# A change to a kernel

A Trainium2 kernel in raw Bass. Each change is traced through the code before it is run; then its result is given, and at the end why.

## The inputs

From the reference program:

~~~python
D_MODEL = 1024
BATCH = 1
SEQ = 512
DEPTH = 2
N_MIXERS = 4
DN_ALPHA = (2.0 * DEPTH) ** 0.25
DN_BETA = (8.0 * DEPTH) ** -0.25
LN_EPS = 1e-5
GDN_HEADS = 8
GDN_DK = D_MODEL // GDN_HEADS
GDN_DV = D_MODEL // GDN_HEADS
GDN_CONV = 4
GDN_CHUNK = 64
RET_HEADS = 4
RET_DK = D_MODEL // RET_HEADS
RET_DV = 2 * D_MODEL // RET_HEADS
RET_CHUNK = 128
RET_ROPE_BASE = 10000.0
GMLP_CHUNK = 128
GMLP_WIDTH = 2 * D_MODEL
GMLP_GROUPS = 8
SB_HEADS = 16
SB_DH = D_MODEL // SB_HEADS
SB_BLOCK = 128
FFN_HIDDEN = ((8 * D_MODEL // 3 + 255) // 256) * 256
FFN_CONV = 3
F32 = jnp.float32
DEPTH_2 = 1
HG_HEADS = 4
HG_HD = 128
HG_WIDTH = HG_HEADS * HG_HD
HG_CHUNK = 64
NSA_HEADS = 8
NSA_KV_HEADS = 2
NSA_HD = 64
NSA_GROUP = NSA_HEADS // NSA_KV_HEADS
NSA_WIDTH = NSA_HEADS * NSA_HD
NSA_KV_WIDTH = NSA_KV_HEADS * NSA_HD
N_BRANCH = 3
CMP_BLOCK = 32
CMP_STRIDE = 16
CMP_HIDDEN = 256
SLC_BLOCK = 64
SLC_TOPK = 16
SLC_Q_CHUNK = 64
WIN = 512
WIN_Q_BLOCK = 128
ROPE_DIM = NSA_HD // 4
def setup_inputs(seed=0):
    out = dict(first_inputs(seed))
    for name, value in second_inputs(seed + 1).items():
        if name != "x":
            out[name + "_2"] = value
    return out
def setup_inputs(seed=0):
    import zlib
    import numpy as np
    out = dict(_drawn_inputs(seed))
    spreads = {}
    factors = {'cond_b': 8.0,
     'ada_b': 4.429,
     'ffn_conv_b': 8.0,
     'gdn_norm_w': 8.0,
     'norm1_g_2': 6.833,
     'hg_norm_g_2': 22.073,
     'q_norm_g_2': 93.804,
     'k_norm_g_2': 30.593,
     'pe_cmp_2': 200.0,
     'norm2_g_2': 20.198,
     'conv_b_2': 20.775}
    for name, (base, spread) in spreads.items():
        noise = np.random.default_rng([zlib.crc32(name.encode()), seed]).standard_normal(out[name].shape)
        drawn = base * np.exp(spread * noise) if base else spread * noise
        out[name] = __import__('jax').numpy.asarray(drawn.astype(out[name].dtype))
    for name, factor in factors.items():
        out[name] = (out[name] * factor).astype(out[name].dtype)
    return out
~~~

## The kernel

This version passes the check below. Parts that the changes do not touch are left out, as marked.

~~~python
from contextlib import ExitStack
import numpy as np
import concourse.bass as bass
from concourse import mybir
ACT = mybir.ActivationFunctionType
ALU = mybir.AluOpType
F32 = mybir.dt.float32
I32 = mybir.dt.int32
AX = mybir.AxisListType.X
P = 128
D = 1024
T = 512
KC = D // P
NT = T // P
TH = T // 2
# ... lines 16 to 19 left out
FC = FF // P
# ... lines 21 to 35 left out
        self.n, self.plan, self.engine = 0, plan, engine
    def tick(self, *name):
        self.n += 1
        if name:
            self.plan[(self.engine, *name)] = self.n
        return 1
    def mark(self, *name):
        self.plan[(self.engine, *name)] = self.n
# ... lines 44 to 74 left out
def program(nc, dr, out, plan):
    loads = load_order()
    load_at = {key: n for n, key in enumerate(loads)}
    with ExitStack() as ctx:
# ... lines 79 to 82 left out
        B = [ctx.enter_context(nc.psum_tensor(f"bank{i}", [P, 512], F32)) for i in range(8)]
        B4 = [b[:, :].rearrange("p (i c) -> p i c", c=P) for b in B]
        pe_done, act_done, dve_done, pool_done = (sem(n) for n in ("pe_done", "act_done", "dve_done", "pool_done"))
# ... lines 86 to 101 left out
        PE, AC, DV, PO = (Steps(plan, e) for e in ("pe", "act", "dve", "pool"))
        DONE = {"pe": pe_done, "act": act_done, "dve": dve_done, "pool": pool_done}
        def at(*name):
            return plan.get(name, 1)
        ring = sb("ring", [P, SLOTS, SLOT])
        XT = sb("XT", [P, KC, T])
        HT = sb("HT", [P, KC, T])
# ... lines 109 to 113 left out
        ones = sb("ones", [P, 4, P])
# ... lines 115 to 127 left out
        comb_v = sb("comb_v", [P, 4, KC])
        weigh = sb("weigh", [P, 4, KC])
        weigh_sums = sb("weigh_sums", [P, 4])
# ... lines 131 to 142 left out
        def begin(eng, me, stage):
            n = stages.index(stage) if stage in stages else (stages.append(stage) or len(stages) - 1)
            if n and eng is not None:
                for other, steps in (("pe", PE), ("act", AC), ("dve", DV), ("pool", PO)):
                    v = plan.get((other, "end", stages[n - 1]), 0)
                    if v:
                        eng.wait_ge(DONE[other], v)
# ... lines 150 to 157 left out
        def units(pe, key, kc=KC, width=P):
            v = slot_of(pe, key)
            n = min(SLOT // (kc * width), 4)
            return v[:, 0:n * kc * width].rearrange("p (u k n) -> p u k n", u=n, k=kc)
# ... lines 162 to 168 left out
        def ada_rows(b):
            return acc_of(1, 4 * b + (3 if b < 2 else 1)).rearrange("p u c -> p (u c)")
# ... lines 171 to 177 stand in the diff
                acc = acc_of(i, 4 * b + g).rearrange("p u c -> p (u c)")
                last = nc.tensor.matmul(ada_bank(b)[32 * g:32 * g + 32, :], ones[:, 0, 0:32], acc, start=True, stop=True)
            last.then_inc(pe_done, PE.tick("ada_sums", i, b))
        def act_ada_rows(act, i, b):
            act.wait_ge(pe_done, at("pe", "ada_sums", i, b))
            nc.scalar.activation(ada_rows(b), ada_bank(b)[:, :], ACT.Copy).then_inc(act_done, AC.tick("ada_rows", i, b))
# ... lines 184 to 207 left out
        before, bias1 = small[:, 56:64], small[:, 48:56]
# ... lines 209 to 266 left out
        def dve_first(dve):
# ... lines 268 to 276 left out
            def modulated(n):
                nc.vector.tensor_scalar(HT[:, n, :], XT[:, n, :], mod1[:, 0, 8 + n:9 + n], mod[:, 0, n:n + 1], ALU.mult, ALU.add)\
                    .then_inc(dve_done, DV.tick("gdn", "input", n))
# ... lines 280 to 297 left out
        def dve_ada(dve, i, l, k0=0, k1=KC):
# ... lines 299 to 312 left out
            acc = acc_of(i, l)
# ... lines 314 to 324 left out
        squares = [region(19456 + n * T, T) for n in range(2)]
        rstd = region(18944, T)
        mean2 = region(18432, T)
        x_sum, sq_sum = mean2, rstd
        SECOND = "down1"
        G_ONE, G_TWO, G_SQ = 3, 1, 0
        sum_gx, sum_bx, sum_gq = region(17536, T), sel[:, 0:4, :].rearrange("p i c -> p (i c)"), region(12800, T)
        second, second_b, mean = region(0, T), region(T, T), region(2 * T, T)
# ... lines 333 to 425 left out
        def act_mix_out(act):
            tag, norm, keep = "mix_out", "norm5", up_hooks(act, 2)
            begin(act, "act", tag)
            def square(c, n):
                cols = HALVES[c]
                act.wait_ge(dve_done, at("dve", tag, "res", c, n))
                if n >= 2:
                    act.wait_ge(dve_done, at("dve", tag, "sq_sum", c, max(n - 2, 1)))
                nc.scalar.activation(squares[n % 2][:, cols], XT[:, n, cols], ACT.Square).then_inc(act_done, AC.tick(tag, "square", c, n))
            def root(c):
                cols = HALVES[c]
                act.wait_ge(pe_done, at("pe", tag, "sums", c))
                act_rsqrt(act, rstd[:, cols], B[3][:, cols], 5).then_inc(act_done, AC.tick(norm, "rstd", c))
# ... lines 439 to 471 left out
        def dve_mix_out(dve):
            tag, norm = "mix_out", "norm5"
            begin(dve, "dve", tag)
            first, second = dve_weights(dve, 2, 0)
# ... lines 476 to 483 left out
            def normed(c, n):
# ... lines 485 to 510 left out
        def pe_sums(pe, tag, last_chunk, has_mean, has_squares=True):
# ... lines 512 to 525 left out
        def pe_half_sums(pe, tag, c):
# ... lines 527 to 538 left out
        def act_residual(act, tag, order):
            begin(act, "act", tag)
            for m, n in enumerate(order):
                act.wait_ge(dve_done, at("dve", tag, "res", n))
                if m >= 2:
                    act.wait_ge(dve_done, at("dve", tag, "sq_sum", max(m - 2, 1)))
                nc.scalar.activation(squares[m % 2], XT[:, n, :], ACT.Square).then_inc(act_done, AC.tick(tag, "square", m))
            AC.mark("end", tag)
# ... lines 547 to 565 stand in the diff
            if j in (2, 3):
                return wab[:, 4 * (j - 2):4 * (j - 2) + 4, :].rearrange("p k c -> p (k c)")
            return up_m1[j % 2]
        def pe_up(pe, i):
            tag, norm = f"up{i}", ("norm0", "norm2", "norm5")[i]
# ... lines 571 to 638 left out
        def pe_down(pe, i, has_mean, has_squares=True):
# ... lines 640 to 648 left out
            for p in range(KC // 2):
# ... lines 650 to 673 left out
                def m5():
# ... lines 675 to 681 stand in the diff
                if p:
                    pe.wait_ge(dve_done, at("dve", tag, "U2", p - 1))
                product(p, "M6", B[6][:, 0:TH], dn_S2, lambda k: dn_T2[:, k, :], True, ((0, (tag, "T2")),) if p == 0 else ())
# ... lines 685 to 703 stand in the diff
            def square(m):
                act.wait_ge(dve_done, at("dve", tag, "res", ORDER[m]))
                if m >= 2:
                    act.wait_ge(dve_done, at("dve", tag, "sq_sum", max(m - 2, 1)))
                nc.scalar.activation(squares[m % 2], XT[:, ORDER[m], :], ACT.Square).then_inc(act_done, AC.tick(tag, "square", m))
            for p in range(KC // 2):
# ... lines 710 to 716 left out
                    act.wait_ge(dve_done, at("dve", tag, "U2", p - 1))
# ... lines 718 to 726 stand in the diff
            wa, wb = (ring[:, load_at[("down", i, 2 * p + n)] % SLOTS, 0:FC * P].rearrange("p (k n) -> p k n", n=P) for n in range(2))
# ... lines 728 to 737 left out
            def first():
                sum_1()
                sum_3()
            def second():
# ... lines 742 to 753 left out
        def dve_down(dve, i, gate, mi, has_mean, has_squares=True):
# ... lines 755 to 757 left out
            weighted = tag == SECOND
# ... lines 759 to 774 left out
            for p in range(KC // 2):
# ... lines 776 to 779 left out
                if has_squares and p:
# ... lines 781 to 783 left out
                    if weighted:
                        dve_weighted_square(dve, 2 * p - 1)
                    dve_square_sum(dve, tag, 2 * p - 1)
                dve.wait_ge(pe_done, at("pe", tag, "M2", p))
                if p == 0 and i < 2:
                    dve.wait_ge(pool_done, at("pool", ("norm0", "norm2")[i], "affine"))
                add(a, 0, Bg[:, 0:TH], g, ("c11", p))
# ... lines 791 to 797 stand in the diff
                    dve.wait_ge(pe_done, at("pe", tag, "M4", p))
                    add(b, 0, Bx[:, 0:TH], g)
# ... lines 800 to 819 stand in the diff
                nc.vector.tensor_tensor(up_t, Bg[:, TH:T], up_m7, ALU.add).then_inc(dve_done, DV.tick(tag, "t", p))
# ... lines 821 to 834 left out
                add(b, 2, up_U2.rearrange("p (a t) -> p a t", a=1).to_broadcast([P, 2, TH]), g, ("res", b))
                add(a, 1, up_U2, g)
# ... lines 837 to 855 stand in the diff
        ffn_u = region(FC * T + 2 * T, 2, T)
# ... lines 857 to 862 left out
        ORDER = (1, 0, 3, 2, 5, 4, 7, 6)
# ... lines 864 to 891 left out
        def dve_second_weights(dve):
            g, b = lnp[:, 3, :, 0], lnp[:, 3, :, 1]
            nc.vector.tensor_tensor(weigh[:, G_SQ, :], g, g, ALU.mult).then_inc(dve_done, DV.tick())
            nc.vector.scalar_tensor_tensor(out=weigh[:, G_TWO, :], in0=g, scalar=2.0, in1=b, op0=ALU.mult, op1=ALU.mult).then_inc(dve_done, DV.tick())
            nc.vector.tensor_tensor(weigh[:, 2, :], b, b, ALU.mult).then_inc(dve_done, DV.tick())
            dve.wait_ge(dve_done, DV.n)
            nc.vector.tensor_scalar(weigh[:, G_ONE, :], weigh[:, G_SQ, :], 2.0, None, ALU.mult).then_inc(dve_done, DV.tick())
# ... lines 899 to 922 stand in the diff
            nc.vector.tensor_tensor(x_sum[:, cols], x_sum[:, cols], XT[:, n, cols], ALU.add).then_inc(dve_done, DV.tick(tag, "x_sum", KC - 2, c))
        def dve_half_sq_sum(dve, tag, c):
            cols = HALVES[c]
            dve.wait_ge(act_done, at("act", tag, "square", KC - 2, c))
            dve.wait_ge(dve_done, at("dve", tag, "sq_sum", KC - 3))
            nc.vector.tensor_tensor(sq_sum[:, cols], sq_sum[:, cols], squares[(KC - 2) % 2][:, cols], ALU.add)\
                .then_inc(dve_done, DV.tick(tag, "sq_sum", KC - 2, c))
# ... lines 930 to 932 left out
        def dve_half_var(dve, tag, c):
            cols = HALVES[c]
            dve.wait_ge(act_done, at("act", tag, "mean2", c))
            nc.vector.tensor_tensor(rstd[:, cols], B[2 + c][:, TH:T], mean2[:, cols], ALU.subtract).then_inc(dve_done, DV.tick())
            dve.wait_ge(dve_done, DV.n)
            nc.vector.tensor_scalar(rstd[:, cols], rstd[:, cols], 0.0, None, ALU.max).then_inc(dve_done, DV.tick(tag, "var", c))
        def dve_half_centre(dve, tag, c, n):
            x = XT[:, n:n + 2, HALVES[c]]
            mean_ = B[2 + c][:, 0:TH].rearrange("p (a t) -> p a t", a=1).to_broadcast([P, 2, TH])
            nc.vector.tensor_tensor(x, x, mean_, ALU.subtract).then_inc(dve_done, DV.tick(tag, "centred", c, n))
        def dve_half_normed(dve, tag, c, n):
            x = XT[:, n:n + 2, HALVES[c]]
            wide = rstd[:, HALVES[c]].rearrange("p (a t) -> p a t", a=1).to_broadcast([P, 2, TH])
            dve.wait_ge(act_done, at("act", tag, "rstd", c))
            dve.wait_ge(dve_done, at("dve", tag, "centred", c, n))
            nc.vector.tensor_tensor(x, x, wide, ALU.mult).then_inc(dve_done, DV.tick(tag, "normed", c, n))
            DV.mark(tag, "normed", c, n + 1)
        def dve_left_norm(dve, tag, part):
            if part == 0:
                dve_half_var(dve, tag, 0)
            for n in (4 * part, 4 * part + 2):
                dve_half_centre(dve, tag, 0, n)
            for n in (4 * part, 4 * part + 2):
                dve_half_normed(dve, tag, 0, n)
# ... lines 957 to 964 left out
        def act_split_norm(act, tag, stats, kept, hooks):
            begin(None, None, tag)
            a, b = ORDER[KC - 1], ORDER[KC - 2]
            def square(m, c, name, n):
                act.wait_ge(dve_done, at("dve", stats, name, n))
                act.wait_ge(dve_done, at("dve", stats, "sq_sum", m - 2))
                nc.scalar.activation(squares[m % 2][:, HALVES[c]], XT[:, ORDER[m], HALVES[c]], ACT.Square)\
                    .then_inc(act_done, AC.tick(stats, "square", m, c))
# ... lines 973 to 975 left out
            def root(c):
                act.wait_ge(dve_done, at("dve", tag, "var", c))
                act_rsqrt(act, rstd[:, HALVES[c]], rstd[:, HALVES[c]], 4).then_inc(act_done, AC.tick(tag, "rstd", c))
            def modulated(c, n):
                cols = HALVES[c]
                act.wait_ge(dve_done, at("dve", tag, "normed", c, n))
# ... lines 982 to 989 stand in the diff
                modulated(0, n)
            square(KC - 2, 1, "res", b)
            square(KC - 1, 1, "res", a)
            AC.mark("end", stats)
            for n in range(4, KC):
                modulated(0, n)
# ... lines 996 to 1004 left out
        def dve_combine(dve, which, i, sc, sh, scaled):
# ... lines 1006 to 1017 left out
        def dve_layer_norm(dve, tag, stats, which, i, sc, sh, scaled):
# ... lines 1019 to 1024 left out
                nc.vector.tensor_scalar(rstd[:, cols], rstd[:, cols], 0.0, None, ALU.max).then_inc(dve_done, DV.tick(tag, "var", c))
# ... lines 1026 to 1029 left out
            def centre(part):
                c, n0, n1 = part
                x = XT[:, n0:n1, HALVES[c]]
                nc.vector.tensor_tensor(x, x, wide(B[2], part), ALU.subtract).then_inc(dve_done, DV.tick(tag, "centred", c, n0))
            centre(parts[0])
            centre(parts[1])
            for m, part in enumerate(parts):
                c, n0, n1 = part
                x = XT[:, n0:n1, HALVES[c]]
                if n0 == 0:
                    dve.wait_ge(act_done, at("act", tag, "rstd", c))
                dve.wait_ge(dve_done, at("dve", tag, "centred", c, n0))
                nc.vector.tensor_tensor(x, x, wide(rstd, part), ALU.mult).then_inc(dve_done, DV.tick(tag, "normed", c, n0))
                if n1 == n0 + 2:
                    DV.mark(tag, "normed", c, n0 + 1)
# ... lines 1045 to 1104 stand in the diff
            DV.mark("end", "norm4")
        def act_root_tables():
            nc.scalar.preload_act_table_set("natural_log_exp_and_others")
        def act_rsqrt(act, out_, src, eps):
            nc.scalar.activation(out_, src, ACT.Ln, bias=gvec[:, eps:eps + 1]).then_inc(act_done, AC.tick())
            act.wait_ge(act_done, AC.n)
            return nc.scalar.activation(out_, out_, ACT.Exp, scale=-0.5)
        def act_layer_norm(act, tag, stats, hooks):
# ... lines 1113 to 1120 left out
            for c, cols in enumerate(HALVES):
                for n in range(KC):
                    act.wait_ge(dve_done, at("dve", tag, "normed", c, n))
                    nc.scalar.activation(HT[:, n, cols], XT[:, n, cols], ACT.Identity, bias=comb_v[:, 1, n:n + 1], scale=comb_v[:, 0, n:n + 1])\
                        .then_inc(act_done, AC.tick(tag, READY[c], n))
                    if (c, n) in hooks:
                        hooks[(c, n)]()
# ... lines 1128 to 1148 stand in the diff
            for n in range(KC):
                pool.wait_ge(act_done, at("act", tag, after, n))
                nc.gpsimd.tensor_scalar(XT[:, n, :], XT[:, n, :], comb_v[:, 2, n:n + 1], comb_v[:, 3, n:n + 1], ALU.mult, ALU.add)\
                    .then_inc(pool_done, PO.tick(tag, "affine", n))
            PO.mark(tag, "affine")
# ... lines 1154 to 1163 stand in the diff
            for j in range(1, width):
                dve.wait_ge(dve_done, DV.n)
# ... lines 1166 to 1170 left out
        def dve_weights(dve, i, j):
# ... lines 1172 to 1177 left out
            def first():
                dve.wait_ge(ring_full[n % SLOTS], landed(n))
                if j >= 2:
                    dve.wait_ge(pe_done, at("pe", tag, "M3", j - 2))
                nc.vector.tensor_tensor(S1, A21, A22, ALU.add).then_inc(dve_done, DV.tick(tag, "S1", j))
                nc.vector.tensor_tensor(A21, A11, A21, ALU.subtract).then_inc(dve_done, DV.tick(tag, "S3", j))
            def second():
# ... lines 1185 to 1204 left out
        def dve_up(dve, i):
            tag, norm = f"up{i}", ("norm0", "norm2", "norm5")[i]
# ... lines 1207 to 1239 left out
            def ada(j, half):
                first_blocks = {1: (0, 0, 2), 2: (0, 2, 5), 3: (0, 5, 8), 7: (1, 0, 4), 8: (1, 4, 8)}
                step = 2 * j + half - 1
# ... lines 1243 to 1248 left out
            for j in range(FC + 1):
                if j < FC:
                    Bg, Bx = up_bank(j), B[2 + j % 2]
                    first, second = dve_weights(dve, i, min(j + 1, FC - 1))
# ... lines 1253 to 2272 left out
            def square(m):
                act.wait_ge(dve_done, at("dve", "ret_out", "res", ORDER[m]))
                if m >= 2:
                    act.wait_ge(dve_done, at("dve", "ret_out", "sq_sum", max(m - 2, 1)))
                nc.scalar.activation(squares[m % 2], XT[:, ORDER[m], :], ACT.Square).then_inc(act_done, AC.tick("ret_out", "square", m))
# ... lines 2278 to 2411 left out
        def pe_ret(pe):
# ... lines 2413 to 2502 left out
            for h in range(RH):
                X = 4 - 4 * (h % 2)
# ... lines 2505 to 2531 left out
        def dve_ret(dve):
# ... lines 2533 to 2573 left out
            def rope(h, parts=(0, 2)):
                X = 4 - 4 * (h % 2)
# ... lines 2576 to 2586 left out
            def centred(h):
                X = 4 - 4 * (h % 2)
# ... lines 2589 to 2622 left out
            for h in range(RH):
                X = 4 - 4 * (h % 2)
# ... lines 2625 to 2705 left out
        def act_ret(act):
# ... lines 2707 to 2718 left out
            def root(h):
                act_root_tables()
                act.wait_ge(pe_done, at("pe", "ret", "var", h))
                act_rsqrt(act, R["rs"], B[5 - 4 * (h % 2)][:, :], 5).then_inc(act_done, AC.tick("ret", "std", h))
            keep("M7", "qk", 0, None)
            for h in range(RH):
                X, Y = 4 - 4 * (h % 2), 4 * (h % 2)
# ... lines 2726 to 2770 left out
        UNITS = [("f", 0), ("q", 0), ("g", 0), ("n", 0), ("f", 1)] + [("i", x) for x in range(4)] + [("q", 1), ("g", 1), ("n", 1)]
        UNITS += [(kind, x) for x in (2, 3) for kind in "fqgn"] + [(kind, x) for kind in "cv" for x in range(4)]
        FRONT = 3
        AHEAD = 5 * KC
        HG_SLOTS = 18
        FILL_TO = [96, 132, 168, KC * len(UNITS)]
        def fill_to(h, s):
# ... lines 2778 to 2796 stand in the diff
                elif kind == "v":
                    w = slot_of(pe, key)[:, 0:KC * 280].rearrange("p (k n) -> p k n", k=KC)
                    last = nc.tensor.matmul(bank[:, 0:280], HT[:, k, x * P:(x + 1) * P], w[:, k, :], start=(k == 0), stop=(k == KC - 1))
                else:
                    w = units(pe, key)
# ... lines 2802 to 2838 left out
            nc.vector.tensor_scalar(KH[:, h, :], KH[:, h, :], e1[:, h:h + 1], None, ALU.mult).then_inc(dve_done, DV.tick("mix", "f", h))
# ... lines 2840 to 2842 left out
            nc.vector.tensor_tensor_scan(NXT_B[:, h, :], hreset, BH[:, h, :], 0.0, ALU.mult, ALU.add).then_inc(dve_done, DV.tick("mix", "scan", h))
# ... lines 2844 to 2869 left out
        def dve_mix_front(dve):
            def step(ins):
# ... lines 2872 to 2899 left out
        def tiles(v):
# ... lines 2901 to 2907 stand in the diff
                    if kind == "diag":
                        pe.wait_ge(pool_done, at("pool", "hg", "k", h, t))
# ... lines 2910 to 3360 left out
        def dve_nsa(dve):
            begin(dve, "dve", "nsa")
            def step(ins):
# ... lines 3364 to 3431 left out
            def normed(n):
# ... lines 3433 to 3491 left out
        def _(pe):
# ... lines 3493 to 3500 left out
            begin(None, None, "norm1"); PE.mark("end", "norm1")
            pe_ret(pe)
            pe_ret_out(pe)
# ... lines 3504 to 3515 stand in the diff
            begin(None, None, "norm5")
# ... lines 3517 to 3670 left out
    last = np.arange(NCMP) * CS + CB - 1
# ... lines 3672 to 3695 left out
def layout(x):
    f = np.float32
    t = tables()
    A = {}
# ... lines 3700 to 3764 left out
def kernel(**inputs):
    import concourse.bacc as bacc
    from concourse.bass_utils import run_bass_kernel_spmd
    A, W = layout({k: np.asarray(v) for k, v in inputs.items()})
# ... lines 3769 to 3782 left out
~~~

## The check

Each version is built for the chip and then run in the instruction-level simulator with its race detector on. The run must end, and the outputs must be finite and agree with the reference within bounds. A version can fail by a data race, a semaphore race, a deadlock, NaN or inf, wrong values, a read of memory that it has not written, or a refusal by the build. The simulator fills memory that was never written with NaN and refuses most reads of bytes that still belong to an earlier tile.

## Change 1, to the kernel above

~~~diff
--- before.py
+++ after.py
@@ -171,7 +171,7 @@
         def ada_bank(b):
             return B[6] if b < 2 else B[1]
         def ada_turned(i, b):
-            return B4[7] if b < 2 else B4[2] if i == 1 else B4[5]
+            return B4[7] if b < 2 else B4[2]
         def pe_ada_sums(pe, i, b):
             for g in range(4):
                 pe.wait_ge(dve_done, at("dve", "ada", i, 4 * b + g))
@@ -547,19 +547,24 @@
         def pe_keep_clock(pe, n):
             for _ in range(n):
                 nc.tensor.matmul(B[6][:, 0:P], ident[:, :], ident[:, :], start=True, stop=True)
-        def pe_weighted_sums(pe):
-            pe.wait_ge(dve_done, at("dve", SECOND, "weights"))
-            nc.tensor.matmul(B[5][:, 0:3], ones[:, 1, :], weigh_sums[:, 0:3], start=True, stop=True).then_inc(pe_done, PE.tick("norm3", "constants"))
-            pe.wait_ge(dve_done, at("dve", SECOND, "gx", ORDER[-1]))
-            nc.tensor.matmul(B[4][:, :], ones[:, 1, :], sum_gx, start=True, stop=True).then_inc(pe_done, PE.tick("norm3", "gx"))
-            pe.wait_ge(dve_done, at("dve", SECOND, "gq", KC - 1))
-            nc.tensor.matmul(B[0][:, :], ones[:, 1, :], sum_gq, start=True, stop=True).then_inc(pe_done, PE.tick("norm3", "gq"))
-            pe.wait_ge(dve_done, at("dve", SECOND, "bx", ORDER[-1]))
-            nc.tensor.matmul(B[7][:, :], ones[:, 1, :], sum_bx, start=True, stop=True).then_inc(pe_done, PE.tick("norm3", "bx"))
+        def pe_weighted_sums(pe, c):
+            cols = HALVES[c]
+            if c == 0:
+                pe.wait_ge(dve_done, at("dve", SECOND, "weights"))
+                pe.wait_ge(dve_done, at("dve", SECOND, "res", ORDER[KC - 3]))
+                nc.tensor.matmul(B[4][:, TH:TH + 3], ones[:, 1, :], weigh_sums[:, 0:3], start=True, stop=True)
+            else:
+                pe.wait_ge(dve_done, at("dve", "norm3", "square", 0))
+            pe.wait_ge(dve_done, at("dve", SECOND, "gx", c))
+            nc.tensor.matmul(B[0][:, 0:TH], ones[:, 1, :], sum_gx[:, cols], start=True, stop=True)
+            pe.wait_ge(dve_done, at("dve", SECOND, "bx", c))
+            nc.tensor.matmul(B[4][:, 0:TH], ones[:, 1, :], sum_bx[:, cols], start=True, stop=True)
+            pe.wait_ge(dve_done, at("dve", SECOND, "gq", c))
+            nc.tensor.matmul(B[0][:, TH:T], ones[:, 1, :], sum_gq[:, cols], start=True, stop=True).then_inc(pe_done, PE.tick("norm3", "weighted", c))
         HALVES = (slice(0, TH), slice(TH, T))
         READY = ("left", "modulated")
         def wait_input(pe, norm, k):
-            pe.wait_ge(act_done, at("act", norm, "modulated" if norm == "norm4" else "left", k))
+            pe.wait_ge(act_done, at("act", norm, "left", k))
         def up_bank(j):
             return B[2 + j] if j in (2, 3) else B[j % 2]
         def up_kept(j):
@@ -675,7 +680,7 @@
                     pe.wait_ge(dve_done, at("dve", tag, "S1", p))
                     pe.wait_ge(dve_done, at("dve", tag, "c11", p))
                     product(p, "M5", Bg[:, TH:T], dn_S1, lambda k: dn_T1[:, k, :], True)
-                left_first = i == 0 and p == KC // 2 - 1
+                left_first = i < 2 and p == KC // 2 - 1
                 if not left_first:
                     m5()
                 pe.wait_ge(dve_done, at("dve", tag, "S2", p))
@@ -685,19 +690,16 @@
                 if left_first:
                     m5()
                     pe_half_sums(pe, tag, 0)
+                    if i:
+                        pe_weighted_sums(pe, 0)
                 if p == 0:
                     pe.wait_ge(act_done, at("act", tag, "m7", p))
                     m4()
                 pe.wait_ge(dve_done, at("dve", tag, "t", p))
                 pe.wait_ge(dve_done, at("dve", tag, "S4", p))
                 product(p, "M3", Bg[:, TH:T], dn_S4, lambda k: hidden[:, KH2 + k, TH:T], False)
-            if i == 0:
-                return
-            pe_sums(pe, tag, ORDER[-1], has_mean, has_squares)
-            if tag == SECOND:
-                pe_weighted_sums(pe)
-                pe_ada_sums(pe, i + 1, 2)
-                pe_keep_clock(pe, 9)
+            if i == 2:
+                pe_sums(pe, tag, ORDER[-1], has_mean, has_squares)
         def act_down(act, i, has_squares=True):
             tag = f"down{i}"
             begin(None, None, tag)
@@ -718,9 +720,6 @@
                 nc.scalar.activation(up_m1[0], B[p % 2][:, 0:TH], ACT.Copy).then_inc(act_done, AC.tick(tag, "m1", p))
                 act.wait_ge(pe_done, at("pe", tag, "M7", p))
                 nc.scalar.activation(up_m7, B[4 + p % 2][:, 0:TH], ACT.Copy).then_inc(act_done, AC.tick(tag, "m7", p))
-            if has_squares and i:
-                square(KC - 2)
-                square(KC - 1)
             AC.mark("end", tag)
         def down_weights(dve, i, p):
             tag = f"down{i}"
@@ -791,7 +790,15 @@
                 if p == 0:
                     down_weights(dve, i, 0)[1]()
                     dve_tokens(dve, i, 2)
-                if i == 0 and p == KC // 2 - 1:
+                if i < 2 and p == KC // 2 - 1:
+                    if weighted:
+                        dve_combine(dve, 3, 2, None, None, False)
+                        dve_combine(dve, 4, 2, 8, 0, None)
+                        dve_weighted(dve, "gx", a, 0)
+                        dve_weighted(dve, "bx", a, 0)
+                        dve_weighted_square(dve, KC - 1, 0)
+                    else:
+                        dve_combine(dve, 1, 1, 8, 0, True)
                     dve.wait_ge(pe_done, at("pe", tag, "M6", p))
                     dve.wait_ge(act_done, at("act", tag, "m1", p))
                     nc.vector.tensor_tensor(up_U2, B[6][:, 0:TH], up_m1[0], ALU.add).then_inc(dve_done, DV.tick(tag, "U2", p))
@@ -800,20 +807,36 @@
                     dve.wait_ge(dve_done, DV.n)
                     add(b, 0, up_U2, g, ("left", b))
                     dve_half_taken(dve, tag, 0)
+                    if weighted:
+                        dve_weighted(dve, "gx", b, 0)
+                        DV.mark(tag, "gx", 0)
+                        dve_weighted(dve, "bx", b, 0)
+                        DV.mark(tag, "bx", 0)
+                        dve_weighted_square(dve, KC - 2, 0)
+                        DV.mark(tag, "gq", 0)
                     add(b, 1, up_U2, g)
                     add(a, 1, up_U2, g)
-                    dve_combine(dve, 1, 1, 8, 0, True)
                     dve.wait_ge(pe_done, at("pe", tag, "M5", p))
                     dve.wait_ge(act_done, at("act", tag, "m7", p))
                     nc.vector.tensor_tensor(up_t, Bg[:, TH:T], up_m7, ALU.add).then_inc(dve_done, DV.tick(tag, "t", p))
                     dve.wait_ge(dve_done, at("dve", tag, "t", p))
                     add(b, 1, up_t, g, ("res", b))
                     dve_half_x_sum(dve, tag, 1)
-                    dve_left_norm(dve, "norm1", 0)
+                    if weighted:
+                        dve_weighted(dve, "gx", b, 1)
+                        dve_weighted(dve, "bx", b, 1)
+                        dve_second_chain(dve, 0)
+                        dve_half_centre(dve, "norm3", 0, 0)
+                        dve_half_normed(dve, "norm3", 0, 0)
+                        dve_first_affine(dve, 0)
+                        dve_second_scaled(dve, 0, 0)
+                    else:
+                        dve_left_norm(dve, "norm1", 0)
                     dve.wait_ge(pe_done, at("pe", tag, "M3", p))
                     dve.wait_ge(dve_done, DV.n)
                     add(a, 1, Bg[:, TH:T], g, ("res", a))
-                    dve_half_sq_sum(dve, tag, 1)
+                    if not weighted:
+                        dve_half_sq_sum(dve, tag, 1)
                     break
                 dve.wait_ge(pe_done, at("pe", tag, "M5", p))
                 dve.wait_ge(act_done, at("act", tag, "m7", p))
@@ -837,19 +860,14 @@
                 taken(b)
                 if has_squares and p == KC // 2 - 1:
                     dve_square_sum(dve, tag, KC - 2)
-                if weighted:
-                    dve_weighted(dve, "gx", b)
                 dve.wait_ge(pe_done, at("pe", tag, "M3", p))
                 dve.wait_ge(dve_done, DV.n)
                 add(a, 1, Bg[:, TH:T], g, ("res", a))
                 taken(a)
                 if weighted:
-                    dve_weighted(dve, "gx", a)
-                    if p == KC // 2 - 1:
-                        dve_weighted_square(dve, KC - 2)
-                        dve_weighted_square(dve, KC - 1)
-                    dve_weighted(dve, "bx", b)
-                    dve_weighted(dve, "bx", a)
+                    for n in (b, a):
+                        dve_weighted(dve, "gx", n)
+                        dve_weighted(dve, "bx", n)
             DV.mark("end", tag)
         hidden = region(0, FC, T)
         ffn_y = region(FC * T, 2, T)
@@ -899,24 +917,26 @@
             nc.vector.reduce_sum(weigh_sums[:, 0:3], weigh[:, 0:3, :], AX).then_inc(dve_done, DV.tick(SECOND, "weights"))
             dve.wait_ge(dve_done, DV.n)
             dve.wait_ge(pe_done, at("pe", "ada_columns", 2, 1))
-        def dve_weighted(dve, name, n):
-            acc, c = (sum_gx, G_ONE) if name == "gx" else (sum_bx, G_TWO)
+        def dve_weighted(dve, name, n, c=2):
+            acc, g = (sum_gx, G_ONE) if name == "gx" else (sum_bx, G_TWO)
+            cols = (slice(0, TH), slice(TH, T), slice(0, T))[c]
             dve.wait_ge(dve_done, DV.n)
             if n == ORDER[0]:
-                ins = nc.vector.tensor_scalar(acc, XT[:, n, :], weigh[:, c, n:n + 1], None, ALU.mult)
+                ins = nc.vector.tensor_scalar(acc, XT[:, n, :], weigh[:, g, n:n + 1], None, ALU.mult)
             else:
-                ins = nc.vector.scalar_tensor_tensor(out=acc, in0=XT[:, n, :], scalar=weigh[:, c, n:n + 1], in1=acc, op0=ALU.mult, op1=ALU.add)
-            ins.then_inc(dve_done, DV.tick(SECOND, name, n))
-        def dve_weighted_square(dve, m):
-            n = ORDER[m]
-            dve.wait_ge(act_done, at("act", SECOND, "square", m))
+                ins = nc.vector.scalar_tensor_tensor(out=acc[:, cols], in0=XT[:, n, cols], scalar=weigh[:, g, n:n + 1], in1=acc[:, cols],
+                                                     op0=ALU.mult, op1=ALU.add)
+            ins.then_inc(dve_done, DV.tick())
+        def dve_weighted_square(dve, m, c=2):
+            n, cols = ORDER[m], (slice(0, TH), slice(TH, T), slice(0, T))[c]
+            dve.wait_ge(act_done, at("act", SECOND, "square", m) if c == 2 else at("act", SECOND, "square", m, c))
             if m == 0:
                 ins = nc.vector.tensor_scalar(sum_gq, squares[0], weigh[:, G_SQ, n:n + 1], None, ALU.mult)
             else:
                 dve.wait_ge(dve_done, DV.n)
-                ins = nc.vector.scalar_tensor_tensor(out=sum_gq, in0=squares[m % 2], scalar=weigh[:, G_SQ, n:n + 1], in1=sum_gq,
-                                                     op0=ALU.mult, op1=ALU.add)
-            ins.then_inc(dve_done, DV.tick(SECOND, "gq", m))
+                ins = nc.vector.scalar_tensor_tensor(out=sum_gq[:, cols], in0=squares[m % 2][:, cols], scalar=weigh[:, G_SQ, n:n + 1],
+                                                     in1=sum_gq[:, cols], op0=ALU.mult, op1=ALU.add)
+            ins.then_inc(dve_done, DV.tick())
         def dve_half_x_sum(dve, tag, c):
             cols, n = HALVES[c], ORDER[KC - 2]
             dve.wait_ge(dve_done, DV.n)
@@ -982,8 +1002,8 @@
                 nc.scalar.activation(HT[:, n, cols], XT[:, n, cols], ACT.Identity, bias=comb_v[:, 1, n:n + 1], scale=comb_v[:, 0, n:n + 1])\
                     .then_inc(act_done, AC.tick(tag, READY[c], n))
             act_root_tables()
+            square(KC - 1, 0, "c11", KC // 2 - 1)
             square(KC - 2, 0, "left", b)
-            square(KC - 1, 0, "c11", KC // 2 - 1)
             statistic(0)
             root(0)
             for n in range(4):
@@ -1045,60 +1065,79 @@
                 if m + 2 < len(parts):
                     centre(parts[m + 2])
             DV.mark("end", tag)
-        def dve_two_norms(dve):
-            begin(None, None, "norm3")
-            dve_combine(dve, 3, 2, None, None, False)
-            dve_combine(dve, 4, 2, 8, 0, None)
-            dve.wait_ge(act_done, at("act", "norm3", "mean2"))
-            nc.vector.tensor_tensor(rstd, B[3][:, :], mean2, ALU.subtract).then_inc(dve_done, DV.tick())
-            dve.wait_ge(dve_done, DV.n)
-            nc.vector.tensor_scalar(rstd, rstd, 0.0, None, ALU.max).then_inc(dve_done, DV.tick("norm3", "var"))
-            dve.wait_ge(pe_done, at("pe", "norm3", "constants"))
-            nc.vector.tensor_copy(weigh_sums[:, 0:3], B[5][:, 0:3]).then_inc(dve_done, DV.tick("norm3", "constants"))
-            dve.wait_ge(dve_done, DV.n)
-            dve.wait_ge(pe_done, at("pe", "norm3", "gx"))
-            dve.wait_ge(act_done, at("act", "norm3", "mean"))
-            nc.vector.scalar_tensor_tensor(out=second, in0=mean, scalar=weigh_sums[:, 0:1], in1=B[4][:, :], op0=ALU.mult, op1=ALU.subtract)\
+        def dve_second_chain(dve, c):
+            cols = HALVES[c]
+            v, vb, m, r = second[:, cols], second_b[:, cols], mean[:, cols], rstd[:, cols]
+            dve.wait_ge(act_done, at("act", "norm3", "mean", c))
+            dve_half_var(dve, "norm3", c)
+            dve.wait_ge(pe_done, at("pe", "norm3", "weighted", c))
+            if c == 0:
+                nc.vector.tensor_copy(weigh_sums[:, 0:3], B[4][:, TH:TH + 3]).then_inc(dve_done, DV.tick())
+                dve.wait_ge(dve_done, DV.n)
+            nc.vector.scalar_tensor_tensor(out=v, in0=m, scalar=weigh_sums[:, 0:1], in1=B[0][:, 0:TH], op0=ALU.mult, op1=ALU.subtract)\
+                .then_inc(dve_done, DV.tick())
+            nc.vector.scalar_tensor_tensor(out=vb, in0=m, scalar=weigh_sums[:, 1:2], in1=B[4][:, 0:TH], op0=ALU.mult, op1=ALU.subtract)\
                 .then_inc(dve_done, DV.tick())
             dve.wait_ge(dve_done, DV.n)
-            nc.vector.tensor_tensor(second, second, mean, ALU.mult).then_inc(dve_done, DV.tick())
+            nc.vector.tensor_tensor(v, v, m, ALU.mult).then_inc(dve_done, DV.tick())
             dve.wait_ge(dve_done, DV.n)
-            dve.wait_ge(pe_done, at("pe", "norm3", "gq"))
-            nc.vector.tensor_tensor(second, second, B[0][:, :], ALU.add).then_inc(dve_done, DV.tick())
-            dve.wait_ge(pe_done, at("pe", "norm3", "bx"))
-            nc.vector.scalar_tensor_tensor(out=second_b, in0=mean, scalar=weigh_sums[:, 1:2], in1=B[7][:, :], op0=ALU.mult, op1=ALU.subtract)\
+            nc.vector.tensor_tensor(v, v, B[0][:, TH:T], ALU.add).then_inc(dve_done, DV.tick())
+            dve.wait_ge(act_done, at("act", "norm3", "rstd", c))
+            dve.wait_ge(dve_done, DV.n)
+            nc.vector.tensor_tensor(v, v, r, ALU.mult).then_inc(dve_done, DV.tick())
+            dve.wait_ge(dve_done, DV.n)
+            nc.vector.tensor_tensor(v, v, vb, ALU.subtract).then_inc(dve_done, DV.tick())
+            dve.wait_ge(dve_done, DV.n)
+            nc.vector.tensor_tensor(v, v, r, ALU.mult).then_inc(dve_done, DV.tick())
+            dve.wait_ge(dve_done, DV.n)
+            nc.vector.tensor_scalar(v, v, weigh_sums[:, 2:3], 0.0, ALU.add, ALU.max).then_inc(dve_done, DV.tick("norm3", "square", c))
+        def dve_first_affine(dve, c):
+            cols = HALVES[c]
+            dve.wait_ge(dve_done, DV.n)
+            nc.vector.tensor_scalar(XT[:, 0, cols], XT[:, 0, cols], comb_v[:, 2, 0:1], comb_v[:, 3, 0:1], ALU.mult, ALU.add)\
                 .then_inc(dve_done, DV.tick())
-            dve.wait_ge(act_done, at("act", "norm3", "rstd"))
             dve.wait_ge(dve_done, DV.n)
-            nc.vector.tensor_tensor(second, second, rstd, ALU.mult).then_inc(dve_done, DV.tick())
-            dve.wait_ge(dve_done, DV.n)
-            nc.vector.tensor_tensor(second, second, second_b, ALU.subtract).then_inc(dve_done, DV.tick())
-            dve.wait_ge(dve_done, DV.n)
-            nc.vector.tensor_tensor(second, second, rstd, ALU.mult).then_inc(dve_done, DV.tick())
-            dve.wait_ge(dve_done, DV.n)
-            nc.vector.tensor_scalar(second, second, weigh_sums[:, 2:3], 0.0, ALU.add, ALU.max).then_inc(dve_done, DV.tick("norm3", "square"))
-            def centre(n):
-                nc.vector.tensor_tensor(XT[:, n, :], XT[:, n, :], B[2][:, :], ALU.subtract).then_inc(dve_done, DV.tick("norm3", "centred", n))
-            def norm(n):
-                dve.wait_ge(dve_done, at("dve", "norm3", "centred", n))
-                nc.vector.tensor_tensor(XT[:, n, :], XT[:, n, :], rstd, ALU.mult).then_inc(dve_done, DV.tick("norm3", "normed", n))
-            def scale(n):
-                if n:
-                    dve.wait_ge(pool_done, at("pool", "norm3", "affine", n))
-                nc.vector.scalar_tensor_tensor(out=HT[:, n, :], in0=XT[:, n, :], scalar=comb_v[:, 0, n:n + 1], in1=second,
-                                               op0=ALU.mult, op1=ALU.mult).then_inc(dve_done, DV.tick("norm4", "normed", n))
-            centre(0)
-            norm(0)
-            dve.wait_ge(dve_done, DV.n)
-            nc.vector.tensor_scalar(XT[:, 0, :], XT[:, 0, :], comb_v[:, 2, 0:1], comb_v[:, 3, 0:1], ALU.mult, ALU.add).then_inc(dve_done, DV.tick())
-            centre(1)
-            norm(1)
-            dve.wait_ge(act_done, at("act", "norm4", "rstd"))
-            for n in range(KC):
-                scale(n)
-                if n + 2 < KC:
-                    centre(n + 2)
-                    norm(n + 2)
+        def dve_second_scaled(dve, c, n):
+            cols = HALVES[c]
+            dve.wait_ge(act_done, at("act", "norm4", "rstd", c))
+            if n:
+                dve.wait_ge(pool_done, at("pool", "norm3", "affine", c, n))
+            nc.vector.scalar_tensor_tensor(out=HT[:, n, cols], in0=XT[:, n, cols], scalar=comb_v[:, 0, n:n + 1], in1=second[:, cols],
+                                           op0=ALU.mult, op1=ALU.mult).then_inc(dve_done, DV.tick("norm4", "normed", c, n))
+        def dve_two_norms(dve):
+            a, b = ORDER[KC - 1], ORDER[KC - 2]
+            begin(None, None, "norm3")
+            dve_half_centre(dve, "norm3", 0, 2)
+            dve_half_normed(dve, "norm3", 0, 2)
+            dve_second_scaled(dve, 0, 1)
+            dve_half_sq_sum(dve, SECOND, 1)
+            dve_weighted_square(dve, KC - 2, 1)
+            dve_second_scaled(dve, 0, 2)
+            dve_half_centre(dve, "norm3", 0, 4)
+            dve_half_normed(dve, "norm3", 0, 4)
+            dve_weighted(dve, "gx", a, 1)
+            DV.mark(SECOND, "gx", 1)
+            dve_second_scaled(dve, 0, 3)
+            dve_weighted(dve, "bx", a, 1)
+            DV.mark(SECOND, "bx", 1)
+            dve_weighted_square(dve, KC - 1, 1)
+            DV.mark(SECOND, "gq", 1)
+            dve_second_scaled(dve, 0, 4)
+            dve_half_centre(dve, "norm3", 0, 6)
+            dve_half_normed(dve, "norm3", 0, 6)
+            for n in range(5, KC):
+                dve_second_scaled(dve, 0, n)
+            dve_second_chain(dve, 1)
+            dve_half_centre(dve, "norm3", 1, 0)
+            dve_half_normed(dve, "norm3", 1, 0)
+            dve_first_affine(dve, 1)
+            dve_second_scaled(dve, 1, 0)
+            for n in range(2, KC, 2):
+                dve_half_centre(dve, "norm3", 1, n)
+                dve_half_normed(dve, "norm3", 1, n)
+                dve_second_scaled(dve, 1, n - 1)
+                dve_second_scaled(dve, 1, n)
+            dve_second_scaled(dve, 1, KC - 1)
             dve_ada_columns(dve, 2, 2)
             DV.mark("end", "norm3")
             begin(None, None, "norm4")
@@ -1128,21 +1167,45 @@
             AC.mark("end", tag)
         def act_two_norms(act, stats):
             begin(None, None, "norm3")
+            a, b = ORDER[KC - 1], ORDER[KC - 2]
+            def square(m, c, name, n):
+                act.wait_ge(dve_done, at("dve", stats, name, n))
+                act.wait_ge(dve_done, at("dve", stats, "sq_sum", m - 2))
+                nc.scalar.activation(squares[m % 2][:, HALVES[c]], XT[:, ORDER[m], HALVES[c]], ACT.Square)\
+                    .then_inc(act_done, AC.tick(stats, "square", m, c))
+            def first(c):
+                cols = HALVES[c]
+                act.wait_ge(pe_done, at("pe", stats, "sums", c))
+                nc.scalar.activation(mean2[:, cols], B[2 + c][:, 0:TH], ACT.Square).then_inc(act_done, AC.tick("norm3", "mean2", c))
+                nc.scalar.activation(mean[:, cols], B[2 + c][:, 0:TH], ACT.Copy).then_inc(act_done, AC.tick("norm3", "mean", c))
+                act.wait_ge(dve_done, at("dve", "norm3", "var", c))
+                act_rsqrt(act, rstd[:, cols], rstd[:, cols], 4).then_inc(act_done, AC.tick("norm3", "rstd", c))
+            def root(c):
+                cols = HALVES[c]
+                act.wait_ge(dve_done, at("dve", "norm3", "square", c))
+                act_rsqrt(act, second[:, cols], second[:, cols], 5).then_inc(act_done, AC.tick("norm4", "rstd", c))
+            def modulated(c, n):
+                cols = HALVES[c]
+                act.wait_ge(dve_done, at("dve", "norm4", "normed", c, n))
+                nc.scalar.activation(HT[:, n, cols], HT[:, n, cols], ACT.Identity, bias=comb_v[:, 1, n:n + 1])\
+                    .then_inc(act_done, AC.tick("norm4", READY[c], n))
             act_root_tables()
-            act.wait_ge(pe_done, at("pe", stats, "sums", KC - 1))
-            nc.scalar.activation(mean2, B[2][:, :], ACT.Square).then_inc(act_done, AC.tick("norm3", "mean2"))
-            nc.scalar.activation(mean, B[2][:, :], ACT.Copy).then_inc(act_done, AC.tick("norm3", "mean"))
-            act.wait_ge(dve_done, at("dve", "norm3", "var"))
-            act_rsqrt(act, rstd, rstd, 4).then_inc(act_done, AC.tick("norm3", "rstd"))
+            square(KC - 1, 0, "c11", KC // 2 - 1)
+            square(KC - 2, 0, "left", b)
+            first(0)
+            square(KC - 2, 1, "res", b)
+            root(0)
+            modulated(0, 0)
+            square(KC - 1, 1, "res", a)
+            for n in range(1, KC):
+                modulated(0, n)
+            first(1)
             act_ada_rows(act, 2, 2)
             AC.mark("end", "norm3")
             begin(None, None, "norm4")
-            act.wait_ge(dve_done, at("dve", "norm3", "square"))
-            act_rsqrt(act, second, second, 5).then_inc(act_done, AC.tick("norm4", "rstd"))
+            root(1)
             for n in range(KC):
-                act.wait_ge(dve_done, at("dve", "norm4", "normed", n))
-                nc.scalar.activation(HT[:, n, :], HT[:, n, :], ACT.Identity, bias=comb_v[:, 1, n:n + 1])\
-                    .then_inc(act_done, AC.tick("norm4", "modulated", n))
+                modulated(1, n)
             AC.mark("end", "norm4")
         def pool_layer_norm(pool, tag, after="modulated"):
             begin(None, None, tag)
@@ -1154,10 +1217,11 @@
             PO.mark("end", tag)
         def pool_two_norms(pool):
             begin(None, None, "norm3")
-            for n in range(1, KC):
-                pool.wait_ge(dve_done, at("dve", "norm3", "normed", n))
-                nc.gpsimd.tensor_scalar(XT[:, n, :], XT[:, n, :], comb_v[:, 2, n:n + 1], comb_v[:, 3, n:n + 1], ALU.mult, ALU.add)\
-                    .then_inc(pool_done, PO.tick("norm3", "affine", n))
+            for c, cols in enumerate(HALVES):
+                for n in range(1, KC):
+                    pool.wait_ge(dve_done, at("dve", "norm3", "normed", c, n))
+                    nc.gpsimd.tensor_scalar(XT[:, n, cols], XT[:, n, cols], comb_v[:, 2, n:n + 1], comb_v[:, 3, n:n + 1], ALU.mult, ALU.add)\
+                        .then_inc(pool_done, PO.tick("norm3", "affine", c, n))
             PO.mark("end", "norm3")
         def conv(dve, out_, src, taps, width):
             nc.vector.tensor_scalar(out_, src[:, :], taps(width - 1), None, ALU.mult).then_inc(dve_done, DV.tick())
@@ -2778,19 +2842,26 @@
             first = FILL_TO[h - 1] if h else AHEAD
             return first + (FILL_TO[h] - first) * (s + 1) // HG_SLOTS
         def unit_bank(c):
-            return B[(6, 7, 4, 3)[c] if c < 4 else 6 + c % 2]
+            return B[(6, 7, 5, 3)[c] if c < 4 else 6 + c % 2]
         def units_done(h, s):
             return fill_to(h, s) // KC
+        def pe_front(pe, c, k0, k1):
+            cols = HALVES[c]
+            w = units(pe, ("mix", 0))
+            for k in range(k0, k1):
+                pe.wait_ge(act_done, at("act", "norm4", READY[c], k))
+                for u in range(FRONT):
+                    last = nc.tensor.matmul(unit_bank(u)[:, cols], w[:, "qfgn".index(UNITS[u][0]), k, :], HT[:, k, cols], start=(k == 0), stop=(k == KC - 1))
+                    if c and k == KC - 1:
+                        last.then_inc(pe_done, PE.tick("mix", "unit", u))
         def pe_fill(pe, steps, n):
             for step in range(steps[0], n):
-                c, k = (step % FRONT, step // FRONT) if step < FRONT * KC else (step // KC, step % KC)
+                c, k = step // KC, step % KC
                 kind, x = UNITS[c]
                 bank = unit_bank(c)
                 key = {"i": ("mix_hi", 0), "c": ("mix_c", 0), "v": ("mix_v", 0)}.get(kind, ("mix", x))
                 if k == 0 and c >= 4:
                     pe.wait_ge(act_done, at("act", "mix", "unit", 0 if c == 4 else c - 2))
-                if c == 0:
-                    wait_input(pe, "norm4", k)
                 if kind == "i":
                     w = slot_of(pe, key).rearrange("p (k n) -> p k n", k=KC)
                     last = nc.tensor.matmul(bank[:, :], HT[:, k, x * P:(x + 1) * P], w[:, k, :], start=(k == 0), stop=(k == KC - 1))
@@ -2901,7 +2972,7 @@
             return v.rearrange("p (i c) -> p i c", c=P)
         def pe_hg(pe):
             begin(None, None, "mix")
-            steps = [0]
+            steps = [FRONT * KC]
             pe_fill(pe, steps, AHEAD)
             for h in range(HH):
                 for t, (kind, x) in enumerate(TASKS):
@@ -3504,12 +3575,18 @@
             begin(None, None, "norm2"); PE.mark("end", "norm2")
             pe_up(pe, 1)
             pe_down(pe, 1, True)
-            begin(None, None, "norm3"); PE.mark("end", "norm3")
+            begin(None, None, "norm3")
+            pe_keep_clock(pe, 8)
+            pe_front(pe, 0, 0, 5)
+            pe_half_sums(pe, "down1", 1)
+            pe_weighted_sums(pe, 1)
+            pe_ada_sums(pe, 2, 2)
+            PE.mark("end", "norm3")
             begin(None, None, "norm4")
-            pe.wait_ge(dve_done, at("dve", "norm3", "constants"))
+            pe_front(pe, 0, 5, KC)
             pe_ada_columns(pe, 2, 2)
             PE.mark("end", "norm4")
-            pe_keep_clock(pe, 30)
+            pe_front(pe, 1, 0, KC)
             pe_hg(pe)
             pe_nsa(pe)
             pe_mix_out(pe)
~~~

### Trace

1. The hunks in order.
   - `ada_turned` puts b >= 2 in `B4[2]` always.
   - `pe_weighted_sums` is cut into halves on B[0] and B[4]; `wait_input` always waits for `left`.
   - `pe_down` takes the `left_first` order for i < 2 and calls `pe_sums` only for i == 2.
   - `act_down` loses its last two squares.
   - `dve_down` gets a weighted branch at p = 3 with marks gx/bx/gq 0.
   - `dve_weighted` and `dve_weighted_square` take a half c.
   - `act_split_norm` swaps its first two squares.
   - `dve_two_norms` is rewritten with `dve_second_chain`, `dve_first_affine` and `dve_second_scaled`.
   - The ACT and Pool two-norm code is halved.
   - `unit_bank(2)` moves from B[4] to B[5]; `pe_front` runs units 0..2 by half; `steps` starts at 24.

2. Does `ada_turned` in B[2] meet the mean still in B[2]? The mean of half 0 is `B[2][:, 0:TH]`, read by `dve_half_centre` for c = 0. `act_ada_rows(act, 2, 2)` follows `first(1)`, which waits for `("norm3","var",1)`. DVE issues that after the last half-0 centre (n = 6). The lines of `pe_ada_columns` are left out, but they consume those rows. PE also waits for `left` 7 first, and that follows the same centre.

3. Weighted banks, half 0. For p = 2 the act copies read B[0] (m1) and B[4] (m7). PE waits for `res` of ORDER[5] = 4, the end of p = 2 on DVE, before writing B[4]. For p = 3 the copies use B[1] and B[5]. Constants land at `B[4][:, 256:259]`. The later `start=True` at 0:256 clears bits, not data, as the Trainium skill's PSUM page says. The copy out waits for `weighted 0`. Half 1 waits for `("norm3","square",0)`, which is after every DVE read of B[0] and B[4] for half 0. This holds.

4. Is there a cycle at p = 3? DVE waits for act `square 7,0`, which needs `c11` of p = 3 (already issued) and sq_sum 5 (top of p = 3). ACT reaches it after copying m7, which needs M7 on PE. M7's line is left out; nothing printed makes it depend on U2 of p = 3. Next DVE needs act `square 6,0`, which needs `left 7`, issued by then. PE then sees gx, bx and gq of half 0, all before `t`, and goes on to M3. `dve_second_chain(0)` needs sums 0, mean 0, weighted 0 and rstd 0, none of which needs M3. `root(0)` follows act `square(6,1,"res",7)`, and `res 7` precedes the chain. No cycle is visible.

5. Storage overlap: `second`, `second_b` and `mean` lie over hidden chunks 0, 1 and 2. M3 for p = 3 still reads `hidden[:, KH2 + k, TH:T]`. FC = 22 and KH2 would be 11, so those are chunks 11..21. Chunks 0..2 are free once sums 0 completes behind the earlier matmuls, since matmuls complete in program order.

6. Now the DVE tail of p = 3, run by hand for c = 0: `dve_second_chain(0)`, `dve_half_centre(..., 0, 0)`, `dve_half_normed(..., 0, 0)`, `dve_first_affine(0)`, `dve_second_scaled(0, 0)`. Say the affine gets tick A.
   - `dve_half_centre` writes XT chunks 0 and 1, left.
   - `dve_half_normed` waits for act rstd and for `centred`, then multiplies.
   - `dve_first_affine` waits for `DV.n` = A-1, then writes `XT[:, 0, 0:256]` and increments to A.
   - `dve_second_scaled` waits for `("act","norm4","rstd",0)`. With n = 0 the `if n:` pool wait is skipped. It then reads `in0=XT[:, 0, 0:256]`.

7. Does the rstd wait imply tick A? `root(0)` waits for `("dve","norm3","square",0)`, the last tick of `dve_second_chain`, issued before centre, normed and affine. So act rstd can be complete with dve_done below A. No Pool instruction touches chunk 0, as Pool loops from n = 1. Thus neither the rstd wait nor a Pool wait covers A between the affine's write and the scale's read.

8. Could the engine's own order cover it? The Trainium skill's VectorE page states that the DRAIN does not make a same-engine read-after-write safe: with no semaphore between two consecutive ops, the tail of the previous output was read stale. The removed code differed. After the affine it issued `centre(1)` and `norm(1)`, and `norm(1)` waited for `centred 1`, a tick above the affine's, before `scale(0)`. That cover went away with the block.

9. The same pair occurs for c = 1: `dve_first_affine(dve, 1)` is followed at once by `dve_second_scaled(dve, 1, 0)`, whose only wait is norm4 rstd 1, again released by `square 1` from before the affine. The pair is in both halves.

10. Other n: `dve_second_scaled(0, 1)` waits for pool affine 0,1, which follows `normed 0,1`, marked by `dve_half_normed`. Chunks 1..7 are covered in both halves, and so is the act read of HT through `normed c,n`.

11. Half 1: `pe_half_sums(1)` writes B[3], with its own wait lines left out. Its last square follows `res 6`, after DVE read M3. Centres of half 1 follow act mean 1, so XT right is intact for the sums. `square 7,1` follows `res 6` on ACT, and gq for the right half takes m = 6 then 7, giving all eight chunks.

12. Front: units 0..2 go to B[6], B[7], B[5]. The left half ends at k = 7 before `pe_front(1)` uses `start=True`, so the cleared bits cost nothing. B[3] for unit 3 is written after `modulated 7`, past all centres reading B[3]. Ticks for the three units fall at c = 1, k = 7. For c = 4 the wait on act unit 0 stays. Later hg bank uses are left out.

13. Weighing: deadlock, bank use and values close on the printed lines. What stands is a write and read of `XT[:, 0, cols]` on the Vector engine that the waits of `dve_second_scaled` do not order, twice. The race detector should report it before any value comparison, so a data race is the forecast.

Verdict before the run: it fails with a data race (chance of passing: 6 in 100).

### Result

The version passed the check. It also gave the right result on a Trainium2 chip.

## Why change 1 passed

A near version failed with a data race:

~~~text
PsumBankConflict: PSUM bank conflict (core 0): DVE READ(bank2) and the earlier Activation READ(bank2) both use PSUM bank 2, partitions 0-31, and nothing orders them: the earlier instruction is Activation instruction #827 and engine DVE is only synchronized with Activation instructions through #826.
Prior Instruction I-11701 : ACT Activation out=[dt.float32@arena_set+1024:[[26000, 128], [1, 256]]] in=[dt.float32@bank2_set:[[512, 128], [1, 256]], 0, 1, 0] func=ActivationFunctionType.Copy  update:S[act_done]++1
[cut]
~~~

From that version to this one (the hunks that bear on the fault; 2 others are left out):

~~~diff
--- before.py
+++ after.py
@@ -1069,13 +1069,12 @@
             cols = HALVES[c]
             v, vb, m, r = second[:, cols], second_b[:, cols], mean[:, cols], rstd[:, cols]
+            dve.wait_ge(act_done, at("act", "norm3", "mean", c))
             dve_half_var(dve, "norm3", c)
-            dve.wait_ge(pe_done, at("pe", "norm3", "gx", c))
+            dve.wait_ge(pe_done, at("pe", "norm3", "weighted", c))
             if c == 0:
                 nc.vector.tensor_copy(weigh_sums[:, 0:3], B[4][:, TH:TH + 3]).then_inc(dve_done, DV.tick())
                 dve.wait_ge(dve_done, DV.n)
-            dve.wait_ge(act_done, at("act", "norm3", "mean", c))
             nc.vector.scalar_tensor_tensor(out=v, in0=m, scalar=weigh_sums[:, 0:1], in1=B[0][:, 0:TH], op0=ALU.mult, op1=ALU.subtract)\
                 .then_inc(dve_done, DV.tick())
-            dve.wait_ge(pe_done, at("pe", "norm3", "bx", c))
             nc.vector.scalar_tensor_tensor(out=vb, in0=m, scalar=weigh_sums[:, 1:2], in1=B[4][:, 0:TH], op0=ALU.mult, op1=ALU.subtract)\
                 .then_inc(dve_done, DV.tick())
~~~

The change could most easily have broken on PSUM bank 2. For half 0, ACT reads `B[2 + c][:, 0:TH]` twice, as Square into `mean2` and as Copy into `mean`. `dve_half_var` reads `B[2 + c][:, TH:T]` of the same bank.

The near version entered `dve_half_var` with only its own wait for `mean2`, and its wait for `mean` came after the variance. The message fits: the earlier instruction is the ACT Copy, #827, and DVE is synchronized only through #826, which is likely the Square. The DVE instruction is not named, but it is likely the subtraction in `dve_half_var`.

The passing version puts `dve.wait_ge(act_done, at("act", "norm3", "mean", c))` before `dve_half_var(dve, "norm3", c)`. Both ACT reads are then finished before `dve_half_var` reads the bank, in either half.

The deciding rule comes from the message, and the Trainium skill's PSUM page agrees. Two engines may not access one bank and 32-partition quadrant together, even as two reads at disjoint columns.

The affine-to-scale pair on `XT[:, 0, cols]` has a printed semaphore edge, the `dve.wait_ge(dve_done, DV.n)` that closes `dve_first_affine`, and the run raised nothing. The printed evidence does not give the checker's rule for a same-engine pair without such an edge.

The trace in hindsight. Steps 7 to 9 missed the wait between `dve_first_affine` and `dve_second_scaled(dve, 0, 0)`: `dve_first_affine` ends with `dve.wait_ge(dve_done, DV.n)`, which waits for the affine's own tick. Step 13 then wrongly took the pair for one that the race detector should report. The page cited in step 8 measured a stale `[P,1]` scalar and a stale read of only a tile's tail. The page asks for a semaphore between two such ops, and here the wait that closes `dve_first_affine` gives it.

Step 11 cited `mean 1` for the centres, but no step compared `dve_half_var`'s bank 2 read with ACT's Copy from that bank. The first wait of `dve_second_chain`, `dve.wait_ge(act_done, at("act", "norm3", "mean", c))`, showed both the risk and its closure.

The second half named in step 9 has the same wait.

To carry over. When a statistics chain is split into halves that share a PSUM bank between ACT and DVE, check that DVE's first access waits for ACT's last read of that bank, even at other columns. Before calling a same-engine wait missing, read the helper to its last line: here `dve_first_affine` closes with `dve.wait_ge(dve_done, DV.n)`.
